# A change to a kernel

A Trainium2 kernel in raw Bass. Each change is traced through the code before it is run; then its result is given, and at the end why.

## The inputs

From the reference program:

~~~python
D_MODEL = 1024
BATCH = 1
SEQ = 256
DEPTH = 2
GRID_W = 64
N_MIXERS = 2
NA_HEADS = 16
NA_HEAD_DIM = D_MODEL // NA_HEADS
NA_KH = 8
NA_KW = 16
DA_HEADS = 8
DA_HEAD_DIM = D_MODEL // (2 * DA_HEADS)
Q_BLOCK = 128
T5_BUCKETS = 32
T5_MAX_DIST = 128
D_FF = 2816
CONV_WIDTH = 3
PLE_DIM = 256
N_NORMS = 5
N_A_LAYERS = (DEPTH + 1) // 2
N_B_LAYERS = DEPTH // 2
EPS = 1e-6
DEPTH_2 = 1
HG_HEADS = 4
HG_KDIM = 128
HG_VDIM = 128
HG_FDIM = HG_HEADS * HG_KDIM
HG_WIDTH = HG_HEADS * HG_VDIM
CHUNK = 64
MLA_HEADS = 4
Q_LORA = 256
KV_LORA = 128
NOPE_DIM = 128
ROPE_DIM = 64
V_DIM = 128
QK_DIM = NOPE_DIM + ROPE_DIM
MLA_WIDTH = MLA_HEADS * V_DIM
QBLOCK = 128
ROPE_THETA = 10000.0
MIX_WIDTH = HG_WIDTH + MLA_WIDTH
IN_SIZES = (HG_FDIM, HG_FDIM, HG_WIDTH, HG_WIDTH, Q_LORA, KV_LORA, ROPE_DIM)
IN_WIDTH = sum(IN_SIZES)
_drawn_inputs = setup_inputs
def setup_inputs(seed=0):
    out = dict(first_inputs(seed))
    for name, value in second_inputs(seed + 1).items():
        if name != "x":
            out[name + "_2"] = value
    return out
def setup_inputs(seed=0):
    import zlib
    import numpy as np
    out = dict(_drawn_inputs(seed))
    spreads = {}
    factors = {'ffn_conv_b': 3.507,
     'ln_ffn1_2': 8.0,
     'ln_mix_2': 6.291,
     'hg_out_norm_2': 26.36,
     'q_a_norm_2': 8.0,
     'kv_a_norm_2': 24.4,
     'ln_ffn2_2': 27.742,
     'ln_ple_2': 64.0,
     'ln_final_2': 8.238,
     'p_2': 3.441,
     'w_ple_gate_2': 5.162,
     'w_ple_proj_2': 3.444}
    for name, (base, spread) in spreads.items():
        noise = np.random.default_rng([zlib.crc32(name.encode()), seed]).standard_normal(out[name].shape)
        drawn = base * np.exp(spread * noise) if base else spread * noise
        out[name] = __import__('jax').numpy.asarray(drawn.astype(out[name].dtype))
    for name, factor in factors.items():
        out[name] = (out[name] * factor).astype(out[name].dtype)
    return out
~~~

## The kernel

This version passes the check below. Parts that the changes do not touch are left out, as marked.

~~~python
from contextlib import ExitStack
import math
import numpy as np
import concourse.bass as bass
from concourse import mybir
ALU = mybir.AluOpType
ACT = mybir.ActivationFunctionType
F32 = mybir.dt.float32
F32R = mybir.dt.float32r
I32 = mybir.dt.int32
AX = mybir.AxisListType
P = 128
S = 256
T = S // P
D = 1024
# ... lines 16 to 26 left out
WORK = 4
# ... lines 28 to 32 left out
HG_HEADS, HG_DIM = 4, 128
HGW = HG_HEADS * HG_DIM
MLA_HEADS, NOPE, ROPE, VD = 4, 128, 64, 128
# ... lines 36 to 38 left out
LEVELS = [64, 32, 16, 8, 4, 2, 1, 0]
LEVEL_ORDER = [0, 1, 2, 3, 4, 7, 5, 6]
# ... lines 41 to 54 left out
def plan(w):
    slabs = []
    G = {}
# ... lines 58 to 63 left out
    cols = [0, 0]
    X = {}
    ACC = {}
    def stage(name, groups, steps=()):
        G[name] = count["g"]
        for i in range(groups):
            if i in steps:
                FREE.append(("split", count["h"] + max(n for n, at in enumerate(steps) if at == i) + 1))
            else:
                evacuations[count["g"] % WORK] += 1
                FREE.append(("read", evacuations[count["g"] % WORK]))
            count["g"] += 1
        count["h"] += len(steps)
        H[name] = count["h"]
# ... lines 78 to 86 left out
    def acc_slabs(mat, ph):
        a = ACC[ph] = count["acc"]
        count["acc"] += 5 if PHASES[ph] == "ple" else 4
        if PHASES[ph] in ("na", "da", "mix"):
            for i, key in enumerate(("used", "used", ("acc", a + 3), ("acc", a + 4))):
                n_slab(mat, 1 - i // 2 if PHASES[ph] == "mix" else i // 2, (i % 2) * 512, 512, key)
        else:
            for i, key in enumerate(("used", ("acc", a + 3), "used", ("acc", a + 5))):
                n_slab(mat, i % 2, (i // 2) * 512, 512, key)
    def norm_stage(ph, t):
# ... lines 97 to 99 left out
        stage(f"n{ph}.{t}", 2 if PHASES[ph] == "ple" else 0, (0, 1) * 4)
# ... lines 101 to 110 left out
    for ph, kind in enumerate(PHASES):
        layer = ph // 3 if ph < 6 else 0
        if kind == "ple":
            stage(f"pp{ph}", 3)
        norm_stage(ph, 0)
        if ph == 0:
            stage("vec", 1)
        B[ph] = len(slabs)
        if kind in ("na", "da"):
# ... lines 120 to 123 left out
            for name in BANK_ORDER[ph].split():
                if name == "n1":
                    norm_stage(ph, 1)
                elif name == "taps":
                    stage("taps", 1)
                elif name[0] == "o":
# ... lines 130 to 134 left out
                    stage(f"o{ph}.{name[1]}", 2, (0, 1) * 2)
                elif name[0] in "cTV":
                    stage(f"{name[0]}{ph}.{name[1:]}", 1,
                          (0,) if name[0] == "V" and kind == "na" else ())
                else:
                    stage(f"v{ph}.{name[1:]}", 1)
            for i in range(12):
                if i in COLUMN_SLABS[ph]:
                    n = COLUMN_SLABS[ph].index(i)
# ... lines 144 to 150 left out
        elif kind in ("ffn", "glu"):
            norm_stage(ph, 1)
            stage(f"up{ph}", 2 * EARLY_UP)
            if PHASES[ph + 1] == "ple":
                stage(f"pT{ph + 1}", 1, (0,))
            stage(f"late_up{ph}", 2 * (FT - EARLY_UP))
# ... lines 157 to 163 left out
            B[f"tiles{ph}"] = (0, FT, 2 * FT, 3 * FT)[(1, 4, 6, 8).index(ph)]
# ... lines 165 to 172 left out
        elif kind == "ple":
            pr = w["ple_w_proj"][layer] if ph < 6 else w["w_ple_proj_2"][0]
            ga = w["ple_w_gate"][layer] if ph < 6 else w["w_ple_gate_2"][0]
            stage(f"last_pp{ph}", 1)
# ... lines 177 to 179 left out
        else:
# ... lines 181 to 186 left out
            stage("c0", 1)
# ... lines 188 to 190 left out
            stage("hf0", 1)
            stage("c1", 1)
            stage("hf1", 1)
            for c0, n, bank in ((4 * HGW, QLORA + KVLORA + ROPE, "c1"), (HGW, HGW, "hf1")):
                for kh in range(2):
                    n_slab(win, kh, c0, n, "used" if kh == 0 else ("bank", G[bank]))
            stage("m", 2, (0, 1) * 3)
            stage("hq0", 1)
            t_slab(win, 0, G["hq0"])
            stage("q", 4)
            add(w["w_q_up_2"][0].rearrange("(k p) n -> p k n", p=P), 2, MLA_HEADS * QK, ("bank", G["q"] + 3))
            stage("kn", 2)
            stage("vm", 2)
            add(w["w_kv_up_2"][0].rearrange("(k p) n -> p k n", p=P), 1, MLA_HEADS * (NOPE + VD),
                ("bank", G["vm"] + 1))
            stage("hq1", 1)
            t_slab(win, 256, G["hq1"])
            stage("qt", 4)
            stage("cum", 2)
            stage("kt", 2)
            stage("hi", 2)
            for kh in range(2):
# ... lines 213 to 226 stand in the diff
            B["wo7"] = len(slabs)
            acc_slabs(w["w_out_2"][0], ph)
        if kind in ("na", "da"):
            order = ("post0", "pre0", "post1", "pre1")
        else:
            order = ("post0", "post1", "pre0", "pre1") if kind == "ffn" else ("pre0", "pre1")
# ... lines 233 to 237 left out
def two_blocks(nc, w, out):
    slabs, G, H, B, EV, E, X, ACC, FREE, n_cols = plan(w)
    n_slabs = len(slabs)
    ctx = ExitStack()
    with ctx:
# ... lines 243 to 258 left out
        gb = sb("gb", [P, D])
# ... lines 260 to 281 left out
        Z = sb("Z", [P, 12800])
# ... lines 283 to 298 left out
        hq, lg, kin = z(0, 1024, (4, S)), z(1024, 2048, (T, HGW)), z(2048, 3072, (T, HGW))
        hk, bT, hv = z(3072, 4096, (4, S)), z(4096, 5120, (4, S)), z(5120, 6144, (T, HGW))
        lbr, lbt = z(5120, 6144, (2, HGW)), z(4608, 5120)
# ... lines 302 to 304 left out
        qr, kr = z(9216, 9728, (2, S)), gb[:, HGW:HGW + S]
        sc7 = z(9728, 11776, (4, BANK))
        gate, A = z(6144, 7168, (T, HGW)), z(9728, 11264, (12, P))
        lmask = z(1024, 2048).bitcast(I32).rearrange("p (l t) -> p l t", l=8)
        dec = [z(11776, 12800), z(7168, 8192)]
        qk = [z(2048, 3072) if i in (0, 1, 3, 5, 7) else z(8192, 9216) for i in range(len(LEVELS))]
# ... lines 311 to 316 left out
        rb, rb7 = z(12504, 12760), gb[:, HGW + S:HGW + 2 * S]
# ... lines 318 to 322 left out
        gate_full, gate_read, gate_ready = sem("gate_full"), sem("gate_read"), sem("gate_ready")
        bank_full = [sem(f"bank_full{i}") for i in range(WORK)]
        bank_free = [sem(f"bank_free{i}") for i in range(WORK)]
# ... lines 326 to 348 left out
        dec_in, dec_done, qk_ready, mask_ready = sem("dec_in"), sem("dec_done"), sem("qk_ready"), sem("mask_ready")
# ... lines 350 to 355 left out
        sems = {"used": used, "down": down_done, "acc": acc_full, "gate": gate_full}
        def full(eng, g):
            eng.wait_ge(bank_full[g % WORK], g // WORK + 1)
        def evacuated(eng, g):
            kind, n = FREE[g]
            if kind == "split":
                eng.wait_ge(part_ready, n)
            else:
                eng.wait_ge(bank_free[g % WORK], n)
        def open_bank(pe, g):
            if g >= WORK:
                evacuated(pe, g - WORK)
            return work[:, g % WORK, :]
# ... lines 369 to 396 left out
        def bank(g, a=None):
            v = work[:, g % WORK, :]
            return v if a is None else v.rearrange("p (a b) -> p a b", a=a)
# ... lines 400 to 407 left out
        def split_done(eng, ph, t, k):
            eng.wait_ge(part_ready, H[f"n{ph}.{t}"] - 8 + split_order(ph).index(k) + 1)
# ... lines 410 to 415 left out
        def gate_piece(n):
            if n < 3:
                return xn[:, n // 2, (n % 2) * 512:(n % 2) * 512 + 512], acc[:, n, :]
            return xn[:, 1, 256 * n - 256:256 * n], acc[:, 6 - n, 0:256]
# ... lines 420 to 450 left out
        def _(sp):
# ... lines 452 to 456 left out
            for n, (src, k, c, _) in enumerate(slabs):
# ... lines 458 to 469 left out
            for i, (t, q) in enumerate(((0, 0), (0, 1), (1, 1))):
# ... lines 471 to 475 left out
        def _(pool):
            links = [0]
            def link(ins):
                links[0] += 1
                ins.then_inc(pool_chain, 1)
                pool.wait_ge(pool_chain, links[0])
            def select(view, fill, steps, last):
                for i, (base, pattern, mult, op) in enumerate(steps):
                    ins = pool.affine_select(out=view, in_=view, compare_op=op, fill=fill, base=base,
                                             pattern=pattern, channel_multiplier=mult)
                    if last is not None and i == len(steps) - 1:
                        ins.then_inc(last, 1)
                    else:
                        link(ins)
            names, raised = list(E), [0]
            def powers(name):
                while raised[0] <= names.index(name):
# ... lines 493 to 512 left out
            select(ident[:, :], 1.0, [(0, [[-1, P]], 1, ALU.not_equal)], ident_ready)
# ... lines 514 to 523 left out
            select(wmask[:, 0:16], NEG, [(-92, [[4, 16]], 1, ALU.is_ge)], None)
            select(wmask[:, 0:32], NEG, [(155, [[-4, 32]], -1, ALU.is_ge)], None)
            select(wmask[:, 32:64], NEG, [(-92, [[4, 32]], 1, ALU.is_ge)], None)
            select(wmask[:, 48:64], NEG, [(155 - 64, [[-4, 16]], -1, ALU.is_ge)], None)
            for a, p0, low, high in ((0, 96, 96 - 156, 219 - 96), (1, 0, -28, 91)):
                v = wmask[p0:p0 + 32, 32 * a:32 * a + 32]
                link(pool.memset(v, 0.0))
                select(v, NEG, [(low, [[4, 32]], 1, ALU.is_ge)], None)
                select(v, NEG, [(high, [[-4, 32]], -1, ALU.is_ge)], wmask_ready if a else None)
            pool.wait_ge(wmask_ready, 1)
            link(pool.memset(causal[:, :], 0.0))
            select(causal[:, :], NEG, [(2 * P - 1, [[-1, 384]], -1, ALU.is_ge)], consts_ready)
            link(pool.memset(U[:, :], 1.0))
            select(U[:, :].rearrange("p (c r) -> p c r", c=2), 0.0,
                   [(0, [[CHUNK, 2], [1, CHUNK]], -1, ALU.is_ge), (0, [[-CHUNK, 2], [0, CHUNK]], 1, ALU.is_ge)],
# ... lines 539 to 553 left out
            for h in range(DA_HEADS):
                pool.dma_start(bias[:, h, :], bass.AP(eb_dram.tensor, h * 512, [[1, P], [1, 384]]))\
                    .then_inc(bias_dma, 16)
            for ph in range(1, 10):
# ... lines 558 to 561 left out
                if ph == 6:
                    pool.dma_start(lbr, bass.AP(w["hg_lb_logits_2"].tensor, 0, [[0, P], [HGW, 2], [1, HGW]]))\
                        .then_inc(lb_loaded, 16)
                if ph == 7:
                    powers("ckv1")
                    def fall(i):
                        m = LEVELS[i]
                        bv = bT.rearrange("p a (b r) -> p (a b) r", r=2 * m)
                        dv = dec[i % 2].rearrange("p (b r) -> p b r", r=2 * m)
                        n = 2 * m if m < 64 else m
                        if i >= 2:
                            pool.wait_ge(qk_ready, i - 1)
                        pool.tensor_tensor(dv[:, :, 0:n], bv[:, :, 0:n], over(bv[:, :, m - 1], n), ALU.subtract)\
                            .then_inc(dec_in, 1)
                    for g in range(2):
# ... lines 577 to 595 stand in the diff
                    bv = bT.rearrange("p h (c r) -> p h c r", c=4)
                    dv = dec[1].rearrange("p (h c r) -> p h c r", h=4, c=4)
                    last = bv[:, :, :, CHUNK - 1]
                    pool.wait_ge(qk_ready, len(LEVELS) - 2)
                    pool.tensor_tensor(dv[:, :, 0:2, :], bv[:, :, 0:2, :], over(last[:, :, 0:2], CHUNK), ALU.subtract)
                    pool.tensor_copy(dv[:, :, 2, :], bv[:, :, 2, :])
                    link(pool.tensor_tensor(dv[:, :, 3, :], bv[:, :, 3, :], over(last[:, :, 2], CHUNK), ALU.add))
# ... lines 603 to 606 left out
        def _(act):
            fed = [0]
            def feed(upto):
                while fed[0] < min(upto, n_slabs):
                    n = fed[0]
                    act.wait_ge(landed[n % RAW], 16 * (n // RAW + 1))
                    if n >= RING:
                        released(act, n - RING)
                    size = slabs[n][1] * slabs[n][2]
                    act.activation(w_hi[:, n % RING, 0:size], raw[:, n % RAW, 0:size], ACT.Copy).then_inc(hi_done, 1)
                    fed[0] += 1
# ... lines 618 to 632 left out
            def tile_parts(ph, t, steps=range(8)):
                if ph < 10:
                    for i in steps:
                        if i >= 2:
                            act.wait_ge(part_ready, H[f"n{ph}.{t}"] - 8 + i - 1)
                        elif (ph, t) in ACC_TURN:
                            act.wait_ge(turn_full, 2 * ACC_TURN.index((ph, t)) + i + 1)
                        else:
                            full(act, G[f"n{ph}.{t}"] + i)
# ... lines 642 to 666 left out
            def gates(ph, n):
# ... lines 668 to 670 left out
                dst, src = gate_piece(n)
# ... lines 672 to 689 left out
            def scales_out(ph):
                act.wait_ge(scales_full, UNSCALED.index(ph) + 1)
# ... lines 692 to 744 left out
            def evac(g, dst, src, func=ACT.Copy):
                full(act, g)
                act.activation(dst, src, func).then_inc(bank_free[g % WORK], 1)
# ... lines 748 to 763 left out
            def head_squares(ph, u):
# ... lines 765 to 771 left out
                act.activation(bass.AP(o.tensor, o.offset, [o.ap[0], [-D, 2], [1, P]]), bank(g)[:, 0:S]
                               .rearrange("p (a b) -> p a b", a=2), ACT.Copy).then_inc(bank_free[g % WORK], 1)
# ... lines 774 to 983 left out
            def gains(src, n):
                act.dma_start(gb[:, 0:n], bass.AP(src.tensor, src.offset, [[0, P], [1, n]])).then_inc(gb_loaded, 16)
            def mixer(b):
# ... lines 987 to 990 left out
                def latents(t):
                    g, r = G[f"c{t}"], root(t)
                    full(act, g)
# ... lines 994 to 997 left out
                def forget(t):
                    g = G[f"hf{t}"]
                    full(act, g)
                    act.activation(lg[:, t, :], bank(g), ACT.Sigmoid, scale=root(t)).then_inc(f_sig, 1)
                    act.wait_ge(minus_ready, t + 1)
                    act.activation(kin[:, t, :], bank(g), ACT.Sigmoid, scale=minus_r[:, t:t + 1])\
                        .then_inc(bank_free[g % WORK], 1)
# ... lines 1005 to 1007 left out
                def decay(i):
                    m = LEVELS[i]
                    act.wait_ge(dec_in, i + 1)
                    dv = dec[i % 2].rearrange("p (b h r) -> p b h r", h=2, r=m)
                    act.activation(dv[:, :, 0, :], dv[:, :, 0, :], ACT.Exp, scale=-1.0)
                    src = bT.rearrange("p a (b h r) -> p (a b) h r", h=2, r=m)[:, :, 1, :] if m == 64 else dv[:, :, 1, :]
                    act.activation(dv[:, :, 1, :], src, ACT.Exp).then_inc(dec_done, 1)
# ... lines 1015 to 1022 left out
                for i in range(3):
                    for t in range(T):
                        if i == 0:
                            full(act, G["m"] + t)
# ... lines 1027 to 1049 left out
                for i in range(2):
                    evac(G["kt"] + i, hk[:, 2 * i:2 * i + 2, :], bank(G["kt"] + i, 2))
                feed(b + 13)
                decay(0)
                exps7(0)
                exps7(1)
                for t in range(T):
                    full(act, G["hi"] + t)
                    act.activation(hv[:, t, :], bank(G["hi"] + t), ACT.Copy, scale=root(t))\
                        .then_inc(bank_free[(G["hi"] + t) % WORK], 1)
                weights_turned7(0)
                weights_turned7(1)
                feed(b + 14)
# ... lines 1063 to 1070 stand in the diff
                    full(act, G["omla"] + t)
                    split(aux_hi[:, :, t * P:(t + 1) * P], backwards(bank(G["omla"] + t, 4)))
                decay(3)
                decay(4)
                act.wait_ge(gate_full, T)
                for t in range(T):
                    act.activation(gate[:, t, :], acc[:, t, :], ACT.Copy, scale=root(t)).then_inc(gate_read, 1)
                decay(5)
                decay(6)
                feed(b + 16)
                act.wait_ge(dec_in, len(LEVELS))
# ... lines 1082 to 1086 left out
                for t in range(T):
                    act.activation(gate[:, t, :], gate[:, t, :], ACT.Silu).then_inc(gate_ready, 1)
                evac(G["cross"], A[:, 8:12, :], bank(G["cross"], 4))
                for t in range(T):
                    full(act, G["ho"] + t)
# ... lines 1092 to 1094 left out
                for t in range(T):
                    full(act, G["om"] + t)
# ... lines 1097 to 1100 left out
            act.dma_start(z(11864, 12120), bass.AP(w["da_lambda"].tensor, 0, [[0, P], [1, 256]])).then_inc(lam_loaded, 16)
# ... lines 1102 to 1105 left out
            evacuated(act, G["vec"])
# ... lines 1107 to 1117 left out
            for ph, kind in enumerate(PHASES):
                b = B[ph]
                if ph in (1, 2, 4, 5, 8):
                    gains({1: w["norm_g"][0, 3], 2: w["norm_g"][1, 1], 4: w["norm_g"][1, 3],
                           5: w["hg_out_norm_2"][0].rearrange("h c -> (h c)"), 8: w["ln_final_2"]}[ph], HGW if ph == 5 else D)
# ... lines 1123 to 1142 left out
        def _(dve):
            links, fed = [0], [0]
            def link(ins):
                links[0] += 1
                ins.then_inc(dve_chain, 1)
                dve.wait_ge(dve_chain, links[0])
            def feed(upto):
                while fed[0] < min(upto, n_slabs):
                    n = fed[0]
                    dve.wait_ge(hi_done, n + 1)
                    size = slabs[n][1] * slabs[n][2]
                    dve.tensor_tensor(w_lo[:, n % RING, 0:size], raw[:, n % RAW, 0:size],
                                      w_hi[:, n % RING, 0:size].bitcast(F32), ALU.subtract).then_inc(lo_done, 1)
                    fed[0] += 1
# ... lines 1157 to 1243 left out
            def first_rows_out():
# ... lines 1245 to 1247 left out
                for q in range(2):
                    half = slice(q * 512, (q + 1) * 512)
                    dve.scalar_tensor_tensor(out=xn[:, 0, half], in0=x[:, 0, half], scalar=rstd[:, c:c + 1],
                                             in1=gb[:, half], op0=ALU.mult, op1=ALU.mult).then_inc(out_ready, 1)
            def scaled_columns(c0, c1):
# ... lines 1253 to 1256 left out
                dve.tensor_tensor(xn[:, 1, c0:c1], x[:, 1, c0:c1], gb[:, c0:c1], ALU.mult).then_inc(out_scaled, 1)
# ... lines 1258 to 1350 left out
            def weights(ph, u):
                dve.wait_ge(exp_done, exps_before(ph) + 4 * (u + 1))
                link(dve.reciprocal(rinv[:, u % 4, :], rsum[:, u % 4, :]))
                link(dve.scalar_tensor_tensor(out=coef[:, u % 4, :], in0=rinv[:, u % 4, 2:4], scalar=lamc[:, 3:4],
                                              in1=rsum[:, u % 4, 0:2], op0=ALU.mult, op1=ALU.mult))
                s = 2 * (u % 2)
                for a in range(2):
                    ins = dve.scalar_tensor_tensor(out=sc[:, s, a * S:(a + 1) * S],
                                                   in0=sc[:, s + 1, a * S:(a + 1) * S], scalar=coef[:, u % 4, a:a + 1],
                                                   in1=sc[:, s, a * S:(a + 1) * S], op0=ALU.mult, op1=ALU.add)
                ins.then_inc(w_ready, 1)
# ... lines 1362 to 1481 left out
            def output7(u):
# ... lines 1483 to 1490 left out
                ins.then_inc(bank_free[g % WORK], 1)
# ... lines 1492 to 1504 left out
            def ffn(ph, kind):
# ... lines 1506 to 1511 left out
                for c in range(FT):
# ... lines 1513 to 1515 left out
                    full(dve, g)
                    src, hid = gsum[:, c % 2, :], hid32[:, c % 2, :]
                    dve.tensor_reduce(src, bank(g).rearrange("p (e s) -> p s e", e=2), AX.X, ALU.add)\
                        .then_inc(bank_free[g % WORK], 1)
                    evacuated(dve, g)
                    if c == 0:
                        dve.wait_ge(scales_ready, UNSCALED.index(ph) + 1)
# ... lines 1523 to 1541 left out
                    full(dve, g + 1)
                    dve.tensor_reduce(hid, bank(g + 1).rearrange("p (e s) -> p s e", e=2), AX.X, ALU.add)\
                        .then_inc(bank_free[(g + 1) % WORK], 1)
                    evacuated(dve, g + 1)
# ... lines 1546 to 1589 left out
            def mixer(b):
                def latents(t):
# ... lines 1592 to 1597 left out
                    dve.tensor_scalar(cn[:, t, QLORA:384], bank(g)[:, QLORA:384], rstd[:, c:c + 1], rstd[:, r:r + 1],
                                      ALU.mult, ALU.mult)\
                        .then_inc(bank_free[g % WORK], 1)
                def forget(t):
# ... lines 1602 to 1605 left out
                    evacuated(dve, G[f"hf{t}"])
                    dve.tensor_tensor(kin[:, t, :], kin[:, t, :], lbr[:, 1, :], ALU.mult).then_inc(kin_ready, 1)
                def rope():
                    for i in range(4):
                        evacuated(dve, G["q"] + i)
# ... lines 1611 to 1614 left out
                    sin, cos = [bass.AP(trig[:, i, :, :].tensor, trig[:, i, :, :].offset,
                                        [trig[:, i, :, :].ap[0], [32, T], [0, 5], [1, 32]]) for i in range(2)]
                    tmp = [rt[:, i, :, :].rearrange("p (t h) c -> p t h c", t=T) for i in range(4)]
                    for i, (u, v) in enumerate(((x1, cos), (x2, sin), (x2, cos), (x1, sin))):
# ... lines 1619 to 1623 left out
                def keyed(i):
                    m = LEVELS[i]
                    halves = dict(h=2, r=m)
                    dv, o = [v.rearrange("p (b h r) -> p b h r", **halves) for v in (dec[i % 2], qk[i])]
                    kv, qv = [v.rearrange("p a (b h r) -> p (a b) h r", **halves) for v in (hk, hq)]
                    dve.wait_ge(dec_done, i + 1)
# ... lines 1630 to 1643 stand in the diff
                    dve.wait_ge(scales_ready, UNSCALED.index(7) + 1)
                    dve.tensor_tensor(hq[:, 2 * i:2 * i + 2, :], bank(g, 2),
                                      bass.AP(rb7.tensor, rb7.offset, [rb7.ap[0], [0, 2], [1, S]]), ALU.mult)\
                        .then_inc(bank_free[g % WORK], 1)
                feed(b + 4)
                tile_parts(7, 1)
# ... lines 1650 to 1669 left out
                for i in range(2):
                    evacuated(dve, G["kt"] + i)
                for i in range(2):
                    evacuated(dve, G[f"hq{i}"])
                feed(b + 13)
                scores7(0)
                scores7(1)
                keyed(0)
                feed(b + 14)
                scores7(2)
# ... lines 1680 to 1692 stand in the diff
                    split(aux_lo[:, :, tile], backwards(bank(G["omla"] + t, 4)), aux_hi[:, :, tile], H["omla"] - 1 + t)
# ... lines 1694 to 1700 stand in the diff
                gather(7)
                keyed(6)
                gather(5)
                dve.wait_ge(dec_done, len(LEVELS))
                d3, o3 = [v.rearrange("p (h t) -> p h t", h=4) for v in (dec[1], qk[7])]
                dve.tensor_tensor(o3[:, :, P:S], hq[:, :, P:S], d3[:, :, P:S], ALU.mult)
                dve.tensor_tensor(o3[:, :, 0:P], hk[:, :, 0:P], d3[:, :, 0:P], ALU.mult).then_inc(qk_ready, 1)
# ... lines 1708 to 1714 stand in the diff
                    g, v = G["ho"] + t, xn[:, t, 0:HGW]
# ... lines 1716 to 1722 stand in the diff
                for t in range(T):
                    tile = slice(t * P, (t + 1) * P)
                    split(hT_lo[:, 0:4, tile], bank(G["om"] + t, 4), hT_hi[:, 0:4, tile], H["om"] - 1 + t)
            g = G["vec"]
            full(dve, g)
            dve.tensor_copy(vecT[:, 0:KT], bank(g)[:, 0:KT]).then_inc(bank_free[g % WORK], 1)
            normed(0, 0)
            evacuated(dve, g)
# ... lines 1731 to 1762 left out
            def taps_out():
# ... lines 1764 to 1767 left out
                full(dve, g)
                dve.tensor_copy(convT[:, :, :], bank(g)[:, 0:2 * N_CONV].rearrange("p (l c) -> p l c", l=2))
                dve.tensor_copy(vecT[:, N_EARLY:N_VEC], bank(g)[:, 2 * N_CONV:2 * N_CONV + N_VEC - N_EARLY])
                dve.tensor_copy(vecT[:, KT:N_EARLY], bank(g)[:, 2 * N_CONV + N_VEC - N_EARLY + KT:2 * N_CONV + N_VEC])\
                    .then_inc(bank_free[g % WORK], 1)
                evacuated(dve, g)
                dve.tensor_scalar(subg[:, :], vecT[:, G_SUBLN:G_SUBLN + 1], 1.0 - LAMBDA_INIT, None, ALU.mult)
            for ph, kind in enumerate(PHASES):
# ... lines 1776 to 1795 left out
        def _(pe):
# ... lines 1797 to 1808 left out
            def cols(i, n=P):
                return slice(i * n, (i + 1) * n)
            def turn(g, blocks):
                b = open_bank(pe, g)
                for i, v in enumerate(blocks):
                    rows, width = v.shape
                    ins = pe.transpose(b[0:width, i * P:i * P + rows], v, ident[0:rows, 0:rows])
                ins.then_inc(bank_full[g % WORK], 1)
            def columns(g, n):
                v, b = slab(n), open_bank(pe, g)
# ... lines 1819 to 1822 left out
                ins.then_inc(bank_full[g % WORK], 1)
            def turn_x(ph, t):
                if ph == 10:
                    return
                if PHASES[ph] == "ple":
                    b = [open_bank(pe, G[f"n{ph}.{t}"] + i) for i in range(2)]
                    for k in range(KT):
# ... lines 1830 to 1832 left out
                        if k >= KT - 2:
                            ins.then_inc(bank_full[(G[f"n{ph}.{t}"] + k % 2) % WORK], 1)
# ... lines 1835 to 1858 left out
            def turn_taps():
# ... lines 1860 to 1871 left out
                ins.then_inc(bank_full[g % WORK], 1)
            def rows(g, n, width):
                for kh in range(2):
                    v = slab(n + kh)
                    for t in range(T):
# ... lines 1877 to 1880 left out
                        if kh == 1:
                            ins.then_inc(bank_full[(g + t) % WORK], 1)
                        elif t == 1:
                            ins.then_inc(used, 1)
            def value_rows(ph, half, kh, t):
# ... lines 1886 to 1892 left out
                if kh == 1:
                    ins.then_inc(bank_full[g % WORK], 1)
# ... lines 1895 to 1934 left out
            def half_columns(ph, n):
# ... lines 1936 to 1940 left out
                ins.then_inc(bank_full[g % WORK], 1)
            def first_columns():
# ... lines 1943 to 1952 left out
                for c in range(2):
# ... lines 1954 to 1957 left out
                    ins.then_inc(bank_full[g % WORK], 1)
# ... lines 1959 to 1987 left out
            def unit_values(ph, u):
# ... lines 1989 to 2004 left out
                ins.then_inc(bank_full[g % WORK], 1)
# ... lines 2006 to 2149 left out
            def ffn(ph):
                b0, c0 = B[ph], B[f"tiles{ph}"]
                def first_tile(ks):
                    for i in range(2):
                        pe.wait_ge(hi_done, b0 + i + 1)
                    for k in ks:
                        split_done(pe, ph, 0, k)
                        for c in range(2):
                            for i in range(2):
                                v = w_hi[:, (b0 + i) % RING, :].rearrange("p (k n) -> p k n", k=KT)
                                g = up_bank(ph, c) + i
                                b = open_bank(pe, g) if k == 0 else work[:, g % WORK, :]
                                pe.matmul(b.rearrange("p (e s) -> p e s", e=2)[:, :, cols(0)], v[:, k, cols(c)],
                                          hT_both[:, k, :, cols(0)], start=k == 0, stop=False)
                def second_tile(c):
                    v = [slab(b0 + i) for i in range(2)]
                    d = [work[:, (up_bank(ph, c) + i) % WORK, :] for i in range(2)]
                    for n, (k, i) in enumerate(FIRST_UP if c == 0 else [(k, i) for i in range(2) for k in range(KT)]):
# ... lines 2168 to 2176 left out
                            if last:
                                ins.then_inc(bank_full[(up_bank(ph, c) + i) % WORK], 1)
                def up(c):
                    g, n = up_bank(ph, c), b0 + 3 * (c // 2) - (c >= 2)
                    for i in range(2):
                        v, b = slab(n + i), open_bank(pe, g + i)
# ... lines 2183 to 2188 left out
                        ins.then_inc(bank_full[(g + i) % WORK], 1)
# ... lines 2190 to 2217 left out
                if ple_next(ph):
                    pe.wait_ge(part_ready, H[f"pT{ph + 1}"])
                    v = slab(B[ph + 1])
                    for i in range(4):
# ... lines 2222 to 2224 left out
                        b = open_bank(pe, g)
# ... lines 2226 to 2228 left out
                        ins.then_inc(bank_full[g % WORK], 1)
            def mixer(b):
                def tile_rows(g, n, width, t, kh):
                    v = slab(n + kh)
                    d = open_bank(pe, g) if kh == 0 else work[:, g % WORK, :]
# ... lines 2234 to 2237 left out
                    if kh == 1:
                        ins.then_inc(bank_full[g % WORK], 1)
# ... lines 2240 to 2243 left out
                def forget(t, kh):
                    tile_rows(G[f"hf{t}"], b + 2, HGW, t, kh)
                def values(t, kh):
                    tile_rows(G["hi"] + t, b + 8, HGW, t, kh)
                def gate_piece(t, kh):
                    v = slab(b + 10 + kh)
                    if kh == 0:
                        pe.wait_ge(s_free, units_before[7] + t + 1)
                    for k in range(4):
                        ins = product3(acc[:, t, :], both(hT, every, 4 * kh + k, cols(t)), both(v, every, k, every),
                                       kh == 0 and k == 0, kh == 1 and k == 3)
                    if kh == 1:
                        ins.then_inc(gate_full, 1)
                    elif t == 1:
                        ins.then_inc(used, 1)
# ... lines 2259 to 2269 left out
                def weights(u):
                    pe.wait_ge(exp_done, exps_before(7) + 2 * (u + 1))
                    turn(G[f"T7.{u}"], [sc7[:, u, a * S + k * P:a * S + (k + 1) * P] for k in range(T) for a in range(2)])
                def outputs(u):
                    evacuated(pe, G[f"T7.{u}"])
                    g = G[f"V7.{u}"]
                    d = open_bank(pe, g)
                    for a in range(2):
                        for k in range(T):
                            ins = pe.matmul(d[:, cols(a)], pts7[:, u % 2, cols(2 * k + a)], vm[:, k, cols(u)],
# ... lines 2280 to 2295 stand in the diff
                    if t == 0 and half == 0:
                        pe.wait_ge(part_ready, H["omla"])
                        pe.wait_ge(gate_read, T)
                        pe.wait_ge(s_free, units_before[7] + MLA_HEADS)
                    v = slab(n + half)
                    for k in range(4):
                        ins = product3(acc[:, 2 * t + half, :], both(aux, every, k, cols(t)), both(v, every, k, every),
                                       k == 0, False)
                    if t == 1:
                        ins.then_inc(used, 1)
# ... lines 2306 to 2314 left out
                for t in range(T):
                    evacuated(pe, G[f"c{t}"])
# ... lines 2317 to 2321 left out
                for t in range(T):
                    for i, (c0, c1) in enumerate(((0, 512), (512, 768))):
                        g = G["q"] + 2 * t + i
                        d = open_bank(pe, g)
# ... lines 2326 to 2328 left out
                        ins.then_inc(bank_full[g % WORK], 1)
                v = slab(b + 6)
                for i in range(2):
                    g = G["kn"] + i
                    d = open_bank(pe, g)
# ... lines 2334 to 2336 left out
                    ins.then_inc(bank_full[g % WORK], 1)
                vv = [u[:, 0, :].rearrange("p (h c) -> p h c", h=MLA_HEADS)[:, :, NOPE:NOPE + VD] for u in v]
                for t in range(T):
                    g = G["vm"] + t
                    d = open_bank(pe, g).rearrange("p (h c) -> p h c", h=MLA_HEADS)
                    product3(d, both(aux, every, 2, cols(t)), vv, True, True).then_inc(bank_full[g % WORK], 1)
                columns(G["hq1"], b + 7)
                for i in range(4):
                    evacuated(pe, G["q"] + i)
                for t in range(T):
                    turn(G["qt"] + t, [qtok[:, t, h * QK:h * QK + NOPE] for h in range(MLA_HEADS)])
# ... lines 2348 to 2351 left out
                for i in range(2):
                    g = G["cum"] + i
                    d = open_bank(pe, g)
# ... lines 2355 to 2357 left out
                    ins.then_inc(bank_full[g % WORK], 1)
# ... lines 2359 to 2363 left out
                for i in range(2):
                    evacuated(pe, G["kn"] + i)
                for i in range(4):
                    evacuated(pe, G["qt"] + i)
# ... lines 2368 to 2370 left out
                for t in range(T):
                    evacuated(pe, G["vm"] + t)
                weights(0)
                weights(1)
                scores(1)
                outputs(0)
# ... lines 2377 to 2401 stand in the diff
                o3 = qk[7].rearrange("p (h t) -> p h t", h=4)
                for h in range(HG_HEADS):
                    ins = pe.matmul(d[:, cols(h)], o3[:, h, 0:P], o3[:, h, P:S], start=True, stop=True)
# ... lines 2405 to 2411 stand in the diff
                        evacuated(pe, G["cross"])
                    for h in range(HG_HEADS):
                        if t:
                            pe.matmul(d[:, cols(h)], A[:, 8 + h, :], hv[:, 0, cols(h)], start=True, stop=False)
                        ins = pe.matmul(d[:, cols(h)], A[:, 2 * h + t, :], hv[:, t, cols(h)], start=t == 0, stop=True)
                    ins.then_inc(bank_full[(G["ho"] + t) % WORK], 1)
                late_piece(1, 0)
                pe.wait_ge(xn_ready, X["hg.0"])
                turn(G["om"], [xn[:, 0, cols(i)] for i in range(4)])
                late_piece(1, 1)
# ... lines 2422 to 2436 left out
            for ph, kind in enumerate(PHASES):
# ... lines 2438 to 2470 left out
~~~

## The check

Each version is built for the chip and then run in the instruction-level simulator with its race detector on. The run must end, and the outputs must be finite and agree with the reference within bounds. A version can fail by a data race, a semaphore race, a deadlock, NaN or inf, wrong values, a read of memory that it has not written, or a refusal by the build. The simulator fills memory that was never written with NaN and refuses most reads of bytes that still belong to an earlier tile.

## Change 1, to the kernel above

~~~diff
--- before.py
+++ after.py
@@ -213,14 +213,11 @@
                 n_slab(win, kh, 2 * HGW, HGW, "used" if kh == 0 else ("bank", G["hi"] + 1))
             for kh in range(2):
                 n_slab(win, kh, 3 * HGW, HGW, "used" if kh == 0 else ("gate", T))
-            for u in range(MLA_HEADS):
-                stage(f"T7.{u}", 1)
-                if u == MLA_HEADS - 1:
-                    stage("lev0", 2)
-                stage(f"V7.{u}", 1)
+            for name in ("T7.0", "V7.0", "T7.1", "V7.1", "T7.2", "T7.3", "V7.2", "lev0", "V7.3", "lev1"):
+                stage(name, 1)
             stage("omla", 2, (0, 1))
-            for i in LEVEL_ORDER[1:]:
-                stage(f"lev{i}", 2)
+            for i in LEVEL_ORDER[2:]:
+                stage(f"lev{i}", 1 if LEVELS[i] else 2)
             stage("cross", 1)
             stage("ho", 2)
             stage("om", 2, (0, 1))
@@ -577,19 +574,18 @@
                         evacuated(pool, G["cum"] + g)
                     fall(0)
                     link(pool.memset(lmask[:, :, :], 1))
-                    for i, m in enumerate(LEVELS):
+                    for i, m in list(enumerate(LEVELS))[1:]:
                         done = mask_ready if i == len(LEVELS) - 1 else None
                         if m:
                             n = P // (2 * m)
-                            select(lmask[:, i, :].rearrange("p (b h r) -> p b h r", h=2, r=m), 0,
-                                   [(0, [[-2 * m, n], [0, 2], [0, m]], 1, ALU.is_ge),
-                                    (m - 1, [[2 * m, n], [0, 2], [0, m]], -1, ALU.is_ge),
-                                    (-1, [[0, n], [1, 2], [0, m]], 0, ALU.is_ge)], done)
+                            select(lmask[:, i, 0:P // 2].rearrange("p (b r) -> p b r", r=m), 0,
+                                   [(0, [[-2 * m, n], [0, m]], 1, ALU.is_ge),
+                                    (m - 1, [[2 * m, n], [0, m]], -1, ALU.is_ge)], done)
                         else:
                             select(lmask[:, i, :], 0, [(0, [[-1, P]], 1, ALU.is_equal)], done)
                     pool.wait_ge(s_full, units_before[7] + MLA_HEADS)
                     fall(1)
-                    evacuated(pool, G["T7.3"])
+                    evacuated(pool, G["T7.1"])
                     pool.memset(A[:, 0:8, :], 0.0).then_inc(a_cleared, 1)
                     for i in range(2, len(LEVELS) - 1):
                         fall(i)
@@ -1063,8 +1059,8 @@
                 exps7(2)
                 weights_turned7(2)
                 exps7(3)
+                decay(1)
                 weights_turned7(3)
-                decay(1)
                 feed(b + 15)
                 decay(2)
                 for t in range(T):
@@ -1630,14 +1626,26 @@
                     dve.tensor_tensor(o[:, :, 0, :], kv[:, :, 0, :], dv[:, :, 0, :], ALU.mult)
                     dve.tensor_tensor(o[:, :, 1, :], qv[:, :, 1, :], dv[:, :, 1, :], ALU.mult).then_inc(qk_ready, 1)
                 def gather(i):
+                    g, m = G[f"lev{i}"], LEVELS[i]
+                    full(dve, g)
+                    if i == 0:
+                        dve.tensor_copy(A[0:64, 0:8, 64:P], bank(g, 8)[0:64]).then_inc(bank_free[g % WORK], 1)
+                        return
+                    before = LEVEL_ORDER[LEVEL_ORDER.index(i) - 1]
+                    evacuated(dve, G[f"lev{before}"])
+                    if LEVELS[before] == 0:
+                        evacuated(dve, G[f"lev{before}"] + 1)
+                    v = lmask[:, i, :]
+                    if m:
+                        queries = A[:, 0:8, :].rearrange("p g (b h r) -> p g b h r", h=2, r=m)[:, :, :, 1, :]
+                        mask = bass.AP(v.tensor, v.offset, [v.ap[0], [0, 8], [m, P // (2 * m)], [1, m]])
+                        dve.copy_predicated(queries, mask, bank(g).rearrange("p (g b r) -> p g b r", g=8, r=m))\
+                            .then_inc(bank_free[g % WORK], 1)
+                        return
                     for q in range(2):
-                        g = G[f"lev{i}"] + q
-                        full(dve, g)
-                        if i:
-                            evacuated(dve, G[f"lev{LEVEL_ORDER[LEVEL_ORDER.index(i) - 1]}"] + q)
-                        m = lmask[:, i, :]
-                        dve.copy_predicated(A[:, 4 * q:4 * q + 4, :], bass.AP(m.tensor, m.offset, [m.ap[0], [0, 4], [1, P]]),
-                                            bank(g, 4)).then_inc(bank_free[g % WORK], 1)
+                        full(dve, g + q)
+                        dve.copy_predicated(A[:, 4 * q:4 * q + 4, :], bass.AP(v.tensor, v.offset, [v.ap[0], [0, 4], [1, P]]),
+                                            bank(g + q, 4)).then_inc(bank_free[(g + q) % WORK], 1)
                 def query(i):
                     g = G[f"hq{i}"]
                     full(dve, g)
@@ -1680,13 +1688,13 @@
                 scores7(3)
                 output7(0)
                 output7(1)
-                dve.wait_ge(mask_ready, 1)
+                keyed(1)
                 dve.wait_ge(a_cleared, 1)
                 gather(0)
                 output7(2)
-                keyed(1)
                 output7(3)
                 keyed(2)
+                dve.wait_ge(mask_ready, 1)
                 gather(1)
                 for t in range(T):
                     tile = slice(t * P, (t + 1) * P)
@@ -1694,7 +1702,6 @@
                 keyed(3)
                 gather(2)
                 keyed(4)
-                feed(b + 15)
                 gather(3)
                 keyed(5)
                 gather(4)
@@ -1708,7 +1715,10 @@
                 gather(6)
                 feed(b + 16)
                 dve.wait_ge(gb_loaded, 16 * 5)
-                dve.wait_ge(gate_ready, T)
+                for t in range(T):
+                    dve.wait_ge(gate_ready, t + 1)
+                    ins = dve.tensor_tensor(gate[:, t, :], gate[:, t, :], gb[:, 0:HGW], ALU.mult)
+                link(ins)
                 def gated(t):
                     i, c = E[f"hg{t}"]
                     dve.wait_ge(rstd_done, i + 1)
@@ -1716,7 +1726,6 @@
                     dve.tensor_tensor(v.rearrange("p (h c) -> p h c", h=4), bank(g, 4),
                                       over(rstd[:, c:c + 4], P), ALU.mult).then_inc(bank_free[g % WORK], 1)
                     evacuated(dve, g)
-                    link(dve.tensor_tensor(v, v, gb[:, 0:HGW], ALU.mult))
                     dve.tensor_tensor(v, v, gate[:, t, :], ALU.mult).then_inc(xn_ready, 1)
                 gated(0)
                 gated(1)
@@ -2280,16 +2289,23 @@
                                             start=k == 0, stop=k == 1)
                     ins.then_inc(bank_full[g % WORK], 1)
                 def level(i):
-                    q, k = [qk[i].rearrange("p (h t) -> p h t", h=4)] * 2 if LEVELS[i] else (hq, hk)
-                    if LEVELS[i]:
-                        pe.wait_ge(qk_ready, i + 1)
+                    m, g = LEVELS[i], G[f"lev{i}"]
+                    pe.wait_ge(qk_ready, i + 1)
+                    keys = P // 2 if i == 0 else P
+                    k = qk[i].rearrange("p (g t) -> p g t", g=8)
+                    q = qk[i].rearrange("p (g b h r) -> p g b h r", g=8, h=2, r=m)
+                    d = open_bank(pe, g).rearrange("p (g b r) -> p g b r", g=8, r=m)
+                    for n in range(8):
+                        ins = pe.matmul(d[0:keys, n], k[:, n, 0:keys], q[:, n, :, 1, :], start=True, stop=True)
+                    ins.then_inc(bank_full[g % WORK], 1)
+                def own_tokens(i):
                     for j in range(2):
                         g = G[f"lev{i}"] + j
                         d = open_bank(pe, g)
                         for h in range(2):
                             for t in range(T):
-                                ins = pe.matmul(d[:, cols(2 * h + t)], k[:, 2 * j + h, cols(t)], q[:, 2 * j + h, cols(t)],
-                                                start=True, stop=True)
+                                ins = pe.matmul(d[:, cols(2 * h + t)], hk[:, 2 * j + h, cols(t)],
+                                                hq[:, 2 * j + h, cols(t)], start=True, stop=True)
                         ins.then_inc(bank_full[g % WORK], 1)
                 n = B["wo7"]
                 def late_piece(t, half):
@@ -2377,25 +2393,25 @@
                 outputs(1)
                 gate_piece(0, 0)
                 weights(2)
+                gate_piece(1, 0)
+                weights(3)
                 level(0)
-                weights(3)
                 outputs(2)
-                gate_piece(1, 0)
                 outputs(3)
                 level(1)
+                gate_piece(0, 1)
                 evacuated(pe, G["V7.3"])
                 for t in range(T):
                     turn(G["omla"] + t, [xn[:, t, cols(4 + i)] for i in range(4)])
-                gate_piece(0, 1)
+                gate_piece(1, 1)
                 level(2)
-                gate_piece(1, 1)
                 level(3)
                 late_piece(0, 0)
                 level(4)
-                level(7)
+                own_tokens(7)
                 level(5)
+                late_piece(0, 1)
                 level(6)
-                late_piece(0, 1)
                 pe.wait_ge(qk_ready, len(LEVELS))
                 g = G["cross"]
                 d = open_bank(pe, g)
@@ -2405,7 +2421,7 @@
                 ins.then_inc(bank_full[g % WORK], 1)
                 for i in range(2):
                     evacuated(pe, G["hi"] + i)
-                    evacuated(pe, G["lev6"] + i)
+                evacuated(pe, G["lev6"])
                 for t in range(T):
                     d = open_bank(pe, G["ho"] + t)
                     if t:
~~~

### Trace

1. The hunks in order.
- `plan`: the T7, V7 and lev0/lev1 stages are reordered. Each non-zero level takes one work bank and level 7 takes two.
- Pool: masks are compact, `lmask[:, i, 0:64]`, for levels 1 to 6. Level 0 has no mask. The `A` memset waits for T7.1 instead of T7.3.
- ACT: `decay(1)` moves ahead of `weights_turned7(3)`.
- DVE `gather`: level 0 is a `tensor_copy`. Levels 1 to 6 predicate only the query columns of `A`.
- DVE order: `keyed(1)` moves ahead of `gather(0)`, the `mask_ready` wait moves to before `gather(1)`, and one `feed(b + 15)` goes.
- DVE gate: `gb` is multiplied into `gate` instead of into `xn`.
- PE: `level` writes eight 64-column products into one bank, `own_tokens` is new, and gate pieces, weights and levels are reordered.
- PE tail: one lev6 wait instead of two.

2. Work banks. With T7.0 at g0: V7.0 +1, T7.1 +2, V7.1 +3, T7.2 +4, T7.3 +5, V7.2 +6, lev0 +7, V7.3 +8, lev1 +9, omla +10/+11, lev2 +12, lev3 +13, lev4 +14, lev7 +15/+16, lev5 +17, lev6 +18, cross +19, ho +20/+21, om +22/+23. `open_bank` waits for g-4. PE issues `level(0)` (+7) before `outputs(2)` (+6), which are different banks. Within each residue mod 4 the PE order matches the g order, so `bank_full` and `bank_free` counts agree. Closed by `g // WORK + 1` being counted per bank.

3. Shapes. For m=32, `q[:, n, :, 1, :]` is [128, 2, 32], 64 columns, and eight of them fill 512 fp32, one bank. For m=64, `d[0:64, n]` is written and `bank(g, 8)[0:64]` is read, so no unwritten partitions are read. For m=1 the slice is [128, 64, 1], still 64. The index g = 2h+t agrees with `A[:, 2 * h + t, :]`. Legal: one PSUM source for DVE, mask in SBUF.

4. Masks. Key p is kept for block b where p - 2mb >= 0 and m-1-p+2mb >= 0, the first half of the block. The read AP `[0, 8], [m, P // (2 * m)], [1, m]` walks the same 64 words. The last select, i=7, still raises `mask_ready`, and every earlier one is linked, so one increment covers all. `gather(0)` reads no mask. The wait stands before `gather(1)`. Closed.

5. The `A` memset. `A[:, 0:8]` is z 9728 to 10752, exactly `sc7[0]` and `sc7[1]`. Is the T7.1 wait enough? The last readers are the transposes of `weights(0)` and `weights(1)`. T7.1 is evacuated only after its `bank_full`, and the Trainium skill (TensorE) states that matmuls start and complete in program order, so T7.0's transposes are done too. `sc7[2]` and `sc7[3]` lie outside the memset. Closed.

6. Could the waits form a cycle? ACT `decay(1)` needs `dec_in` 2; Pool's `fall(1)` needs `s_full` from scores, not T7.3. PE `weights(3)` needs V7.0 evacuated, by `output7(0)`, which precedes `keyed(1)`. `level(0)` needs V7.1 evacuated, by `output7(1)`, also earlier. `outputs(3)` needs `weights_turned7(3)`, which follows only `decay(1)`. `late_piece(0, 0)` needs `gate_read`, after `decay(4)`, which needs `qk_ready` 3 from `keyed(2)`; that needs `output7(3)`, which PE supplies earlier. No cycle shows here.

7. The removed `feed(b + 15)`. `B["wo7"]` is b+12, and `late_piece` reads b+12 and b+13, covered by `feed(b + 14)`. Slab b+14 then waits for `feed(b + 16)`. ACT's own `feed(b + 16)` needs b+15 landed in a raw slot; with two or more slots, b+13 or an earlier slab is the one freed. RAW's value is left out, so this is not decided, but no fault is shown.

8. `keyed(1)` ahead of `gather(0)`. The buffer line is `qk = [z(2048, 3072) if i in (0, 1, 3, 5, 7) else z(8192, 9216) ...]`, so `qk[0]` and `qk[1]` are the same 4 KiB per partition. PE `level(0)` reads `qk[0]` as both operands. DVE `keyed(1)` writes all of `qk[1]` in its two `tensor_tensor` lines. In the earlier code `gather(0)` came first, and its `full(dve, g)` for lev0 held `keyed(1)` behind the matmuls. What holds it now?

9. The waits ahead of `keyed(1)`, traced one by one.
- Its own wait is `dve.wait_ge(dec_done, i + 1)`, that is 2, met by `decay(1)`.
- `decay(1)` waits `dec_in` 2, from Pool's `fall(1)`, behind cum, the selects and `s_full`. None comes from `level(0)`.
- ACT before `decay(1)` passes `weights_turned7(2)` on T7.2 and `exps7(3)`. PE issues `weights(2)`, `gate_piece(1, 0)`, `weights(3)`, `level(0)`: T7.2 being full says nothing about `level(0)`.
- DVE before `keyed(1)` passes `output7(0)` and `output7(1)`, whose outputs PE issues before `weights(2)`.
`level(0)` itself waits for `qk_ready` 1, which is a minimum and does not stop it from running after `keyed(1)` has raised 2.

10. Is the overlap reachable? `weights(3)` on PE needs `exp_done` of `exps7(3)`, the ACT instruction group just before `decay(1)`. From that point PE runs four transposes and then `level(0)`, while ACT runs `decay(1)` and DVE starts `keyed(1)`. The two run in parallel, with no edge in either direction. The Trainium skill (architecture) says engines synchronise only through semaphores. If DVE wins, the level-0 scores would also be formed from level-1 keys.

11. The other `qk` reuses. `keyed(3)` follows `gather(1)`, `keyed(4)` follows `gather(2)`, `keyed(5)` follows `gather(3)`, `keyed(6)` follows `gather(4)`, and `o3` follows `gather(5)`; each gather waits for the matmuls that read the buffer. `keyed(2)` is the first level user of z(8192, 9216). Only `keyed(1)` lost its cover.

12. The gate product. `gate_ready` t+1 precedes each multiply, and `link(ins)` on the second precedes `gated`. `gb[:, 0:HGW]` is covered by the `gb_loaded` wait. The single `evacuated(pe, G["lev6"])` covers the last gather, which is in DVE order after the rest. Closed.

13. Weighing. The banks, masks, aliasing of `A` and waits close as printed. The unordered pair in steps 8 to 10, PE reads of `qk[0]` against DVE writes of `qk[1]` in the same SBUF bytes, has no semaphore path on any schedule, so the race detector is expected to report it before any value is compared. The forecast is a data race in SBUF.

Verdict before the run: it fails with a data race (chance of passing: 4 in 100).

### Result

The version failed with a data race.

~~~text
RaceCondition: Single-core race (core 0)
WRITE(Z) without proper synchronization with prior op READ(Z) which is PE instruction #5253, but this WRITE is only synchronized with PE instructions through #5236.
Prior Instruction I-11937 :  PE Matmult wait:S[bank_free1]>=59 out=[dt.float32@work_set+512:[[2048, 64], [1, 64]]] in=[dt.float32@Z_set+2112:[[12800, 128], [1, 64]], dt.float32@Z_set+2048:[[12800, 128], [1, 64]]] start_tensor_calc=True stop_tensor_calc=True tile_size=(128, 64) tile_position=(0, 0) 
Current Instruction I-5129 : DVE TensorTensor wait:S[dec_done]>=2 out=[dt.float32@Z_set+2048:[[12800, 128], [64, 16], [1, 32]]] in=[dt.float32@Z_set+3072:[[12800, 128], [64, 16], [1, 32]], dt.float32@Z_set+7168:[[12800, 128], [64, 16], [1, 32]]] op=AluOpType.mult 
~~~

## Trying a fix

Steps 8 to 10 found this fault: `Current Instruction I-5129` is `keyed(1)` writing `qk[1]` at Z 2048 after `dec_done` 2, while `I-11937`, a matmul of `level(0)`, reads that buffer as `qk[0]`. The repair puts `keyed(1)` behind `gather(0)`, whose `full` covers those matmuls.

~~~diff
--- before.py
+++ after.py
@@ -1689,7 +1689,7 @@
                 output7(0)
                 output7(1)
-                keyed(1)
                 dve.wait_ge(a_cleared, 1)
                 gather(0)
+                keyed(1)
                 output7(2)
                 output7(3)
~~~

`gather(0)` waits for the `bank_full` raised by the last level-0 matmul, so every read of `qk[0]` precedes the write. No cycle appears: `level(0)` needs only `qk_ready` 1 and `output7(1)`, the memset needs T7.1, and `level(1)` comes after `outputs(3)` on PE. `keyed(1)` still precedes the `mask_ready` wait. The remaining risk is a fault behind this one, in the removed `feed(b + 15)`, the compact masks or the early memset; none shows in the printed lines. Chance of passing: 87 in 100.

The patched version passed the check.

The run confirms that the order behind `gather(0)` closes the race and that nothing behind it fails the check; the patched version was not run on a chip. This cures the fault and gives up the overlap of `keyed(1)` with the level-0 matmuls. A `full(dve, G["lev0"])` ahead of `keyed(1)` would also serve (not run). The forecast's "needs only `qk_ready` 1 and `output7(1)`" is false: `weights(3)` comes first on PE and waits for `exp_done`.

## Why change 1 failed

The deciding rule is in the Trainium skill's overview: engines synchronise only through semaphores, and unsynced access to the same memory is a real hazard. Before the change, `full(dve, g)` in `gather(0)` protected the shared buffer, since `keyed(1)` stood behind it in DVE's stream. A chip is therefore exposed too; whether values break depends on timing (not run).

The trace in hindsight. Step 8 found the shared buffer and the lost `full(dve, g)`, and step 9 decided the case; both hold. Step 9's reading of `weights_turned7(2)` as a wait on T7.2 rests on a body left out. Step 7 stayed open because RAW's value is not printed. The patched version still leaves out that `feed(b + 15)` and passes, which settles the doubt for the simulator only.

To carry over. When a producer is moved ahead of a consumer in one engine's stream, check whether the consumer's wait was also what kept another engine's reads of an aliased buffer ahead of the producer's write.
